# A change to a kernel

A Trainium2 kernel in Tile for eight cores. Each change is traced through the code before it is run; then its result is given, and at the end why.

## The inputs

From the reference program:

~~~python
D_MODEL = 1024
BATCH = 1
SEQ = 256
DEPTH = 1
D_MIX = D_MODEL
D_POOL = D_MIX // 2
POOL_WINDOWS = (2, 4, 8, 16)
N_POOL_GROUPS = len(POOL_WINDOWS)
POOL_GROUP = D_POOL // N_POOL_GROUPS
D_ATTN = D_MIX - D_POOL
HEAD_DIM = 64
N_HEADS = D_ATTN // HEAD_DIM
DILATED_PATTERNS = ((128, 1), (512, 4), (2048, 16))
Q_BLOCK = 128
N_EXPERTS = 32
TOP_K = 4
D_EXPERT = D_MODEL
SWIGLU_LIMIT = 7.0
SWIGLU_ALPHA = 1.702
EPS = 1e-5
NEG_INF = -1e30
kernel_name = 'hybrid_pool_dilated_attn_moe'
_drawn_inputs = setup_float32
def setup_float32(seed: int = 0) -> dict:
    key = jax.random.key(0)
    ks = jax.random.split(key, 14)
    f32 = jnp.float32
    d_in = D_POOL + 3 * D_ATTN
    nrm = lambda k, shape, scale: jax.random.normal(k, shape, f32) * scale
    return {
        'x': nrm(ks[0], (BATCH, SEQ, D_MODEL), 1.0),
        'g_mix': 1.0 + nrm(ks[1], (DEPTH, D_MODEL), 0.02),
        'w_in': nrm(ks[2], (DEPTH, D_MODEL, d_in), D_MODEL ** -0.5),
        'w_pool': nrm(ks[3], (DEPTH, N_POOL_GROUPS, POOL_GROUP, POOL_GROUP), POOL_GROUP ** -0.5),
        'pool_scale': 1.0 + nrm(ks[4], (DEPTH, D_POOL), 0.02),
        'w_out': nrm(ks[5], (DEPTH, D_MIX, D_MODEL), D_MIX ** -0.5),
        'g_ffn': 1.0 + nrm(ks[6], (DEPTH, D_MODEL), 0.02),
        'w_router': nrm(ks[7], (DEPTH, D_MODEL, N_EXPERTS), D_MODEL ** -0.5),
        'b_router': nrm(ks[8], (DEPTH, N_EXPERTS), 0.01),
        'w_gu': nrm(ks[9], (DEPTH, N_EXPERTS, D_MODEL, 2 * D_EXPERT), D_MODEL ** -0.5),
        'b_gu': nrm(ks[10], (DEPTH, N_EXPERTS, 2 * D_EXPERT), 0.01),
        'w_down': nrm(ks[11], (DEPTH, N_EXPERTS, D_EXPERT, D_MODEL), D_EXPERT ** -0.5),
        'b_down': nrm(ks[12], (DEPTH, N_EXPERTS, D_MODEL), 0.01),
        'g_final': 1.0 + nrm(ks[13], (D_MODEL,), 0.02),
    }
def setup_float32(seed=0):
    import zlib
    import numpy as np
    out = dict(_drawn_inputs(seed))
    spreads = {}
    factors = {'b_gu': 8.0, 'b_down': 8.0, 'g_final': 2.745}
    for name, (base, spread) in spreads.items():
        noise = np.random.default_rng([zlib.crc32(name.encode()), seed]).standard_normal(out[name].shape)
        drawn = base * np.exp(spread * noise) if base else spread * noise
        out[name] = __import__('jax').numpy.asarray(drawn.astype(out[name].dtype))
    for name, factor in factors.items():
        out[name] = (out[name] * factor).astype(out[name].dtype)
    return out
def setup_inputs():
    return {k: jnp.asarray(v).astype(jnp.bfloat16) for k, v in setup_float32(0).items()}
~~~

## The kernel

This version passes the check below. Parts that the changes do not touch are left out, as marked.

~~~python
import numpy as np
import ml_dtypes
import concourse.bass as bass
import concourse.tile as tile
from concourse import mybir
BF = mybir.dt.bfloat16
F16 = mybir.dt.float16
F32 = mybir.dt.float32
ALU = mybir.AluOpType
ACTF = mybir.ActivationFunctionType
AX = mybir.AxisListType
I32 = mybir.dt.int32
EPS = 1e-5
C = 64
NB = 256 // C
NE = 4
PACE = 4
WARM = 24
PACE_FROM, PACE_TO = 4, 40
HALF_FROM, HALF_TO = 3, 20
D = 1024
CA = 768
LAST_DOWN = [(q * 256, q * 256 + 256, k0, k0 + 4) for q in range(3) for k0 in (0, 4)] + [(CA, D, 0, 4), (CA, D, 4, 6), (CA, D, 6, 7), (CA, D, 7, 8)]
AB = ("core_a", "core_b")
A8 = ("core_a", "core_b", "hbm")
GROUPS = [list(range(8))]
def input_shard_spec():
    return {
        "w_in": (None, "hbm", AB),
        "g_mix": (None, "hbm"),
        "w_pool": (None, AB, "hbm", None),
        "pool_scale": (None, AB),
        "w_gu": (None, A8, None, None),
        "b_gu": (None, A8, None),
        "w_down": (None, A8, None, None),
        "b_down": (None, A8, None),
    }
def _bf(a):
    return np.ascontiguousarray(a.astype(ml_dtypes.bfloat16))
def _consts():
    row = np.zeros((8, 512))
    for c in range(8):
        w = (2, 4, 8, 16)[c // 2]
        row[c, 0:256] = 1.0 / np.minimum(np.arange(256) + 1, w)
        row[c, 256:384] = 1.0 / w
        row[c, 384] = w
    return _bf(row)
def kernel(tc, ins, outs):
# ... lines 49 to 59 left out
    with contextlib.ExitStack() as st:
        pool = lambda name, **k: st.enter_context(tc.tile_pool(name=name, **k))
        const = pool("const", bufs=1)
        wpool = pool("wts", bufs=1)
        x1h = const.tile([32, 2, D], BF, name="x1h")
        blk = const.tile([128, 32], F32, name="blk")
        hxf = const.tile([128, 2, D // 2 + 32], F32, name="hxf")
        hx = hxf[:].bitcast(BF)
        nhalf = const.tile([128, 2], F32, name="nhalf")
        ident = const.tile([128, 128], BF, name="ident")
        ones = const.tile([128, 128], BF, name="ones")
        upper = const.tile([128, 128], BF, name="upper")
        iota_t = const.tile([128, 256], F32, name="iota_t")
        s1 = contextlib.ExitStack()
        ph = s1.enter_context(tc.tile_pool(name="ph1", bufs=1))
        H = D // 2
        gv = ph.tile([4, 128], BF, name="gv")
        gv2 = ph.tile([9, 128], BF, name="gv2")
        x_sb = ph.tile([128, 2, H], BF, name="x_sb")
        w_in_sb = ph.tile([128, 4, H], BF, name="w_in_sb")
# ... lines 80 to 85 left out
        x_own = ph.tile([32, D], BF, name="x_own")
        wo_sb = ph.tile([128, 2, D], BF, name="wo_sb")
        wrow = ph.tile([1, 512], BF, name="wrow")
        nc.gpsimd.memset(ones[:], 1.0)
        nc.gpsimd.affine_select(out=ident[:], in_=ones[:], pattern=[[-1, 128]], compare_op=ALU.is_equal, fill=0.0, base=0, channel_multiplier=1)
        dist = ph.tile([128, 384], I32, name="dist")
        nc.gpsimd.iota(dist[:, 0:128], pattern=[[-1, 128]], base=0, channel_multiplier=1)
        nc.gpsimd.iota(dist[:, 128:384], pattern=[[-1, 256]], base=128, channel_multiplier=1)
        dT = ph.tile([128, 384], I32, name="dT")
# ... lines 95 to 97 left out
        onesf = ph.tile([128, 128], F32, name="onesf")
        nc.gpsimd.memset(onesf[:], 1.0)
        identf = ph.tile([128, 128], F32, name="identf")
        nc.gpsimd.affine_select(out=identf[:], in_=onesf[:], pattern=[[-1, 128]], compare_op=ALU.is_equal, fill=0.0, base=0, channel_multiplier=1)
        epsf = ph.tile([128, 1], F32, name="epsf")
        nc.gpsimd.memset(epsf[:], EPS)
        def follow(op, *deps):
            for dep in deps:
                tc.add_manual_dep(op.ins, dep.ins.name, mybir.DependencyInfo(mybir.DependencyClass.Sync, mybir.DependencyReason.DATA), reason="order of issue")
            return op
        wchunks, wdmas = [0], []
        def wload(src, shape, name):
            t = wpool.tile(shape, BF, name=name, tag="w", bufs=28)
# ... lines 111 to 115 left out
            for o_, i_ in parts:
                d = nc.sync.dma_start(out=o_, in_=i_)
                n = len(wdmas)
                if PACE_FROM <= n < PACE_TO:
                    tc.add_manual_dep(
# ... lines 121 to 143 left out
        def load_down(e, pieces=None):
            src = w_down[e].rearrange("(k p) f -> p k f", p=128)
            if pieces is None:
                wd_t[e] = [wload(src[:, 2 * h : 2 * h + 2, :], [128, 2, D], f"wd{e}_{h}") for h in range(4)]
            else:
                for c0, c1_, k0, k1 in pieces:
                    wd_t.setdefault(e, []).append(wload(src[:, k0:k1, c0:c1_], [128, k1 - k0, c1_ - c0], f"wd{e}_{c0}_{k0}"))
# ... lines 151 to 162 left out
        wp_sb = ph.tile([64, 128], BF, name="wp_sb")
        wr_sb = ph.tile([128, 8, 32], BF, name="wr_sb")
        gw = ph.tile([128, 8], BF, name="gw")
        br_sb = ph.tile([32, 32], BF, name="br_sb")
        bgu = const.tile([8, NE, 2, 128], BF, name="bgu")
        bdn = const.tile([NE, D], BF, name="bdn")
        oh = const.tile([8, 512], BF, name="oh")
        ohq = const.tile([4, 128], BF, name="ohq")
        g4 = const.tile([4, 256], BF, name="g4")
        gfin = const.tile([128, 256], BF, name="gfin")
        def small_loads(pj_done):
# ... lines 174 to 177 left out
            follow(nc.gpsimd.dma_start(out=bgu[:], in_=ins["b_gu"][0].rearrange("e (g j f) -> j e g f", g=2, j=8)), pj_done)
            follow(nc.gpsimd.dma_start(out=bdn[:], in_=ins["b_down"][0]), pj_done)
            follow(nc.gpsimd.dma_start(out=g4[:], in_=ins["g_final"][:].rearrange("(q c) -> q c", q=4)), pj_done)
            follow(nc.gpsimd.affine_select(out=upper[:], in_=ones[:], pattern=[[1, 128]], compare_op=ALU.is_gt, fill=0.0, base=0, channel_multiplier=-1), pj_done)
            follow(nc.gpsimd.iota(iota_t[:], pattern=[[1, 256]], base=1, channel_multiplier=0, allow_small_or_imprecise_dtypes=True), pj_done)
            follow(nc.gpsimd.affine_select(out=oh[:].rearrange("p (j c) -> p j c", j=8), in_=ones[0:8, 0:64].unsqueeze(1).to_broadcast([8, 8, 64]), pattern=[[-1, 8], [0, 64]], compare_op=ALU.is_equal, fill=0.0, base=0, channel_multiplier=1), pj_done)
            follow(nc.gpsimd.affine_select(out=ohq[:].rearrange("p (q c) -> p q c", q=4), in_=ones[0:4, :].rearrange("p (q c) -> p q c", q=4), pattern=[[-1, 4], [0, 32]], compare_op=ALU.is_equal, fill=0.0, base=0, channel_multiplier=1), pj_done)
            d16 = ph.tile([128, 128], I32, name="d16")
            follow(nc.gpsimd.iota(d16[:], pattern=[[-1, 128]], base=128, channel_multiplier=1), pj_done)
            m16 = ph.tile([128, 16], I32, name="m16")
            nc.vector.tensor_scalar(out=m16[:], in0=d16[:, 0:16], scalar1=15, scalar2=None, op0=ALU.bitwise_and)
            m32 = ph.tile([128, 32], I32, name="m32")
            nc.vector.tensor_scalar(out=m32[:], in0=d16[:, 0:32], scalar1=31, scalar2=None, op0=ALU.bitwise_and)
            nc.vector.tensor_scalar(out=blk[:], in0=m32[:], scalar1=0.0, scalar2=None, op0=ALU.is_equal)
            nc.gpsimd.memset(sel_t[:], 0.0)
            for o_ in (0, 48):
                nc.vector.tensor_scalar(out=sel_t[:, o_ : o_ + 16], in0=m16[:], scalar1=0.0, scalar2=None, op0=ALU.is_equal)
        ident = ident[:]
        sel_t = const.tile([128, 64], BF, name="sel_t")
        sel = sel_t[:]
        with s1:
            ps = s1.enter_context(tc.tile_pool(name="ps1", bufs=1, space=bass.MemoryType.PSUM))
            cnt0 = ph.tile([128, 384], BF, name="cnt0")
            nc.vector.tensor_scalar(out=cnt0[:], in0=dist[:], scalar1=128.0, scalar2=None, op0=ALU.is_le)
            early = None
            for m in (3, 15):
                dm = ph.tile([128, 384], I32, name=f"dm{m}")
                early = nc.vector.tensor_scalar(out=dm[:], in0=dist[:], scalar1=m, scalar2=None, op0=ALU.bitwise_and)
                cm = ph.tile([128, 384], BF, name=f"cm{m}")
# ... lines 207 to 210 left out
            warm_ps = ps.tile([128, 512], F32, name="warm_ps", tag="warm")
            line = [None]
            def pin(mm):
                if line[0] is not None:
                    follow(mm, line[0])
                line[0] = mm
            def fill(n):
                for _ in range(n):
                    pin(nc.tensor.matmul(warm_ps[:].rearrange("p (r c) -> p r c", r=4), lhsT=ones[:], rhs=ones[:].unsqueeze(1).to_broadcast([128, 4, 128]), start=True, stop=True))
            for _ in range(WARM):
                nc.tensor.matmul(warm_ps[:, 0:128], lhsT=ones[:], rhs=ones[:], start=True, stop=True)
            gv_ps = ps.tile([128, 4], BF, name="gv_ps", tag="pm")
            nc.tensor.transpose(gv_ps[:], gv[0:4, :], ident[0:4, 0:4])
            gmix = ph.tile([128, 4], F32, name="gmix")
            follow(nc.vector.tensor_copy(out=gmix[:], in_=gv_ps[:]), early)
            ss = ph.tile([128, 2], F32, name="ss")
            junk0 = ph.tile([128, H], BF, name="junk0", tag="junk0")
            junk1 = ph.tile([128, H], BF, name="junk1", tag="junk1")
            nc.scalar.activation(out=junk0[:], in_=x_sb[:, 0, :], func=ACTF.Square, scale=1.0 / 32, accum_out=ss[:, 0:1])
            sq1 = nc.vector.scalar_tensor_tensor(out=junk1[:], in0=x_sb[:, 1, :], scalar=1.0 / D, in1=x_sb[:, 1, :], op0=ALU.mult, op1=ALU.mult, accum_out=ss[:, 1:2])
            follow(sq1, early)
            xT = ph.tile([128, 4, 256], F16, name="xT")
            pt = ps.tile([128, 4, 256], BF, name="pt", tag="pt0")
# ... lines 234 to 236 left out
            for k in range(4):
                if k % 2 == 0:
                    nc.scalar.activation(out=xT[:, k, :], in_=pt[:, k, :], func=ACTF.Copy, scale=gmix[:, k : k + 1])
                else:
                    nc.vector.tensor_scalar(out=xT[:, k, :], in0=pt[:, k, :], scalar1=gmix[:, k : k + 1], scalar2=None, op0=ALU.mult)
            ssr_ps = ps.tile([2, 128], F32, name="ssr_ps", tag="pm2")
            nc.tensor.transpose(ssr_ps[:], ss[:], identf[:])
            ssrow = ph.tile([2, 128], F32, name="ssrow")
            nc.scalar.copy(out=ssrow[:], in_=ssr_ps[:])
            pj = ph.tile([64, 8, 256], F16, name="pj")
            for b in range(2):
                pj_ps = ps.tile([128, 2, 256], F32, name=f"pj_ps{b}", tag=("pt1", "qk")[b])
# ... lines 249 to 254 left out
            sel4 = ph.tile([4, 2], F32, name="sel4")
            nc.vector.tensor_tensor(out=sel4[:], in0=identf[0:4, 0:2], in1=identf[0:4, 2:4], op=ALU.add)
            recvp = ph.tile([64, 8, 256], F16, name="recvp")
            ssall = ph.tile([16, 128], F32, name="ssall")
            rb = ph.tile([128, 256], F32, name="rb")
            rstd = ph.tile([128, 2], F32, name="rstd")
            with tc.collective(replica_groups=GROUPS, shared_outs=[ssall[:], recvp[:]], sems=2) as cc:
                inc_s = cc.remote_dma_broadcast_einops(ssall[:], ssrow[:], remote_sem=cc.sems[0], repeat="R p c -> S (R p) c")
                inc_p = cc.remote_dma_broadcast_einops(recvp[:], pj[:], remote_sem=cc.sems[1], rearrange="R p S t -> S p R t")
                cc.wait_inc(cc.sems[0], inc_s, acquire=[ssall[:]])
                rc_ps = ps.tile([128, 2], F32, name="rc_ps", tag="pm")
                pin(last_pj)
                fill(4)
                pin(nc.tensor.matmul(rc_ps[:], lhsT=ssall[0:4, :], rhs=sel4[:], start=True, stop=True))
                var = nc.vector.tensor_scalar(out=rstd[:], in0=rc_ps[:], scalar1=EPS, scalar2=None, op0=ALU.add)
                nc.gpsimd.tensor_tensor(out=rstd[:], in0=rstd[:], in1=nhalf[:, 0:2], op=ALU.pow)
                dg = ph.tile([128, 2, 128], F32, name="dg")
                for a in range(2):
                    nc.vector.tensor_scalar(out=dg[:, a, :], in0=ident, scalar1=rstd[:, a : a + 1], scalar2=None, op0=ALU.mult)
                rb_ps = ps.tile([128, 256], F32, name="rb_ps", tag="pm2")
                fill(8)
                pin(nc.tensor.matmul(rb_ps[:], lhsT=onesf[:], rhs=dg[:].rearrange("p a t -> p (a t)"), start=True, stop=True))
                nc.scalar.copy(out=rb[:], in_=rb_ps[:])
                cc.wait_inc(cc.sems[1], inc_p, acquire=[recvp[:]])
            small_loads(pj_done)
            wrg = ph.tile([128, 8, 32], F32, name="wrg")
            follow(nc.gpsimd.tensor_tensor(out=wrg[:], in0=wr_sb[:], in1=gw[:].unsqueeze(2).to_broadcast([128, 8, 32]), op=ALU.mult), pj_done)
            ident16 = ph.tile([128, 128], F16, name="ident16")
            follow(nc.vector.tensor_copy(out=ident16[:], in_=ident), pj_done)
            follow(nc.vector.scalar_tensor_tensor(out=cm15[:], in0=dm15[:], scalar=0.0, in1=cnt0[:], op0=ALU.is_equal, op1=ALU.add), pj_done)
            seen = ph.tile([128, 384], BF, name="seen")
            follow(nc.vector.scalar_tensor_tensor(out=seen[:], in0=dist[:], scalar=0.0, in1=cm15[:], op0=ALU.is_ge, op1=ALU.mult), var)
            mneg = ph.tile([128, 384], BF, name="mneg")
            nc.vector.tensor_scalar(out=mneg[:], in0=seen[:], scalar1=0.0, scalar2=-1e30, op0=ALU.is_equal, op1=ALU.mult)
            gv2_ps = ps.tile([128, 9], BF, name="gv2_ps", tag="pm")
            follow(nc.tensor.transpose(gv2_ps[:], gv2[:, :], ident[0:9, 0:9]), pj_done)
            gcol = const.tile([128, 9], F32, name="gcol")
            follow(nc.vector.tensor_copy(out=gcol[:], in_=gv2_ps[:]), pj_done)
            wr_ps = ps.tile([128, 385], F32, name="wr_ps", tag="pt1")
            follow(nc.tensor.matmul(wr_ps[:], lhsT=ones[0:1, :], rhs=wrow[:, 0:385], start=True, stop=True), pj_done, var)
            zrow = ph.tile([1, 128], BF, name="zrow")
            nc.gpsimd.memset(zrow[:], 0.0)
            qk_ps = ps.tile([128, 256], F32, name="qk_ps", tag="qk")
            for i in range(2):
                for h in range(2):
                    pin(nc.tensor.matmul(qk_ps[i * 64 : i * 64 + 64, :], lhsT=ident[0:64, 0:64], rhs=recvp[:, 2 * (1 + i) + h, :], start=(h == 0), stop=(h == 1)))
            uv_ps = ps.tile([128, 2, 128], F32, name="uv_ps", tag="uv")
# ... lines 302 to 305 left out
            qT = ph.tile([64, 256], F16, name="qT")
            kT = ph.tile([64, 256], F16, name="kT")
            nc.vector.scalar_tensor_tensor(out=qT[:], in0=qk_ps[0:64, :], scalar=0.125, in1=rb[0:64, :], op0=ALU.mult, op1=ALU.mult)
            kt_done = nc.vector.tensor_tensor(out=kT[:], in0=qk_ps[64:128, :], in1=rb[64:128, :], op=ALU.mult)
            uv = ph.tile([128, 2, 128], F16, name="uv")
            for a in range(2):
                nc.scalar.activation(out=uv[:, a, :], in_=uv_ps[:, a, :], func=ACTF.Copy, scale=rstd[:, a : a + 1])
            wcol = ph.tile([128, 1], F32, name="wcol")
            follow(nc.vector.tensor_copy(out=wcol[:], in_=wr_ps[:, 384:385]), kt_done)
            band = ph.tile([128, 384], F16, name="band")
            nc.vector.scalar_tensor_tensor(out=band[:], in0=dT[:], scalar=wcol[:, 0:1], in1=wr_ps[:, 0:384], op0=ALU.is_lt, op1=ALU.mult)
            nc.vector.scalar_tensor_tensor(out=band[:], in0=dT[:], scalar=0.0, in1=band[:], op0=ALU.is_ge, op1=ALU.mult)
            for o_ in (0, 256):
                nc.vector.tensor_tensor(out=band[:, o_ : o_ + 128], in0=band[:, o_ : o_ + 128], in1=ident, op=ALU.subtract)
            s_ps = ps.tile([128, 384], F32, name="s_ps", tag="sps")
# ... lines 321 to 323 left out
            pl_ps = ps.tile([64, 256], F32, name="pl_ps", tag="pm2")
# ... lines 325 to 327 left out
            plT = ph.tile([64, 256], F16, name="plT")
            nc.scalar.copy(out=plT[:], in_=pl_ps[:])
            yp_ps = ps.tile([128, 256], F32, name="yp_ps", tag="pm2")
            pin(nc.tensor.matmul(yp_ps[:], lhsT=wp_sb[:], rhs=plT[:], start=True, stop=True))
            fill(2)
            ypT = ph.tile([128, 256], F16, name="ypT")
            nc.scalar.activation(out=ypT[:], in_=yp_ps[:], func=ACTF.Copy, scale=gcol[:, 8:9])
            part = ph.tile([128, 2, D], F16, name="part")
            pp = {}
            for a in range(2):
                for h in range(2):
                    pp[a, h] = ps.tile([128, 512], F32, name=f"pp{a}{h}", tag=("qk", "uv", "pm", "pt1")[a * 2 + h])
                    pin(nc.tensor.matmul(pp[a, h][:], lhsT=ypT[:, a * 128 : (a + 1) * 128], rhs=wo_sb[:, 0, h * 512 : (h + 1) * 512], start=True, stop=False))
            fill(2)
            nm = ph.tile([128, 2], F32, name="nm")
            l = ph.tile([128, 2], F32, name="l")
            p = ph.tile([128, 384], F32, name="p")
            pc = ph.tile([128, 384], F32, name="pc")
            pn = ph.tile([128, 384], F16, name="pn")
            rng = [(0, 128), (128, 384)]
            for a, (lo_, hi_) in enumerate(rng):
                nc.vector.tensor_reduce(out=nm[:, a : a + 1], in_=s_ps[:, lo_:hi_], axis=AX.X, op=ALU.max, negate=True)
                nc.scalar.activation(out=p[:, lo_:hi_], in_=s_ps[:, lo_:hi_], func=ACTF.Exp, bias=nm[:, a : a + 1], scale=1.0)
                nc.vector.scalar_tensor_tensor(out=pc[:, lo_:hi_], in0=p[:, lo_:hi_], scalar=1.0, in1=seen[:, lo_:hi_], op0=ALU.mult, op1=ALU.mult, accum_out=l[:, a : a + 1])
                nc.vector.reciprocal(out=l[:, a : a + 1], in_=l[:, a : a + 1])
                nc.vector.tensor_scalar(out=pn[:, lo_:hi_], in0=pc[:, lo_:hi_], scalar1=l[:, a : a + 1], scalar2=None, op0=ALU.mult)
            pT_ps = ps.tile([128, 384], F16, name="pT_ps", tag="pt0")
            for b in range(3):
                tr = nc.tensor.transpose(pT_ps[:, b * 128 : (b + 1) * 128], pn[:, b * 128 : (b + 1) * 128], ident16[:])
            pin(tr)
            pT = ph.tile([128, 384], F16, name="pT")
            nc.vector.tensor_copy(out=pT[:], in_=pT_ps[:])
            o_ps = ps.tile([64, 256], F32, name="o_ps", tag="pm2")
            nc.tensor.matmul(o_ps[:], lhsT=uv[:, 0, 64:128], rhs=pT[:, 0:256], start=True, stop=False)
            nc.tensor.matmul(o_ps[:, 128:256], lhsT=uv[:, 1, 64:128], rhs=pT[:, 256:384], start=False, stop=True)
            oT = ph.tile([64, 256], F16, name="oT")
            nc.vector.tensor_copy(out=oT[:], in_=o_ps[:])
            for a in range(2):
                for h in range(2):
                    nc.tensor.matmul(pp[a, h][:], lhsT=oT[:, a * 128 : (a + 1) * 128], rhs=wo_sb[0:64, 1, h * 512 : (h + 1) * 512], start=False, stop=True)
                    if h == 0:
                        nc.vector.tensor_copy(out=part[:, a, h * 512 : (h + 1) * 512], in_=pp[a, h][:])
                    else:
                        nc.scalar.copy(out=part[:, a, h * 512 : (h + 1) * 512], in_=pp[a, h][:])
            recv = ph.tile([128, 2, D], F16, name="recv")
            with tc.collective(replica_groups=GROUPS, shared_outs=[recv[:]], sems=1) as cc:
                (sm,) = cc.sems
                inc = cc.remote_dma_broadcast_einops(recv[:], part[:], remote_sem=sm, rearrange="R (S p) a c -> S (R p) a c")
                cc.wait_inc(sm, inc, acquire=[recv[:]])
            x1_ps = [ps.tile([32, 512], F32, name=f"x1_ps{h}", tag=("qk", "uv")[h]) for h in range(2)]
            x1T_ps = ps.tile([128, 8, 32], F32, name="x1T_ps", tag="pm")
# ... lines 379 to 387 left out
            x1T = ph.tile([128, 8, 32], F32, name="x1T")
            nc.vector.tensor_copy(out=x1T[:], in_=x1T_ps[:])
            sq = ph.tile([128, 8, 32], F32, name="sq")
            nc.scalar.activation(out=sq[:], in_=x1T[:], func=ACTF.Square, scale=1.0 / 32)
            lg_ps = ps.tile([32, 64], F32, name="lg_ps", tag="pm2")
            for k in range(8):
# ... lines 394 to 396 left out
            for h in range(2):
                hs = slice(h * 512, (h + 1) * 512)
                for a in range(2):
                    pin(nc.tensor.matmul(x1_ps[h][:], lhsT=sel[:, a * 32 : (a + 1) * 32], rhs=recv[:, a, hs], start=False, stop=(a == 1)))
            fill(22)
            r2 = ph.tile([32, 1], F32, name="r2")
            nc.vector.tensor_scalar(out=r2[:], in0=lg_ps[:, 32:33], scalar1=EPS, scalar2=None, op0=ALU.add)
            nc.gpsimd.tensor_tensor(out=r2[:], in0=r2[:], in1=nhalf[0:32, 0:1], op=ALU.pow)
            hrowf = ph.tile([32, D // 2 + 32], F32, name="hrowf")
            hrow = hrowf[:].bitcast(BF)
            nc.scalar.activation(out=hrow[:, 0:512], in_=x1_ps[0][:], func=ACTF.Copy, scale=r2[:, 0:1])
            lg = ph.tile([32, 32], F32, name="lg")
            nc.vector.scalar_tensor_tensor(out=lg[:], in0=lg_ps[:, 0:32], scalar=r2[:, 0:1], in1=br_sb[:], op0=ALU.mult, op1=ALU.add)
            m8 = ph.tile([32, 8], F32, name="m8")
            nc.vector.max(out=m8[:], in_=lg[:])
            nm2 = ph.tile([32, 1], F32, name="nm2")
            nc.vector.tensor_scalar(out=nm2[:], in0=m8[:, 0:1], scalar1=-1.0, scalar2=None, op0=ALU.mult)
            eg = ph.tile([32, 32], F32, name="eg")
            nc.scalar.activation(out=eg[:], in_=lg[:], func=ACTF.Exp, bias=nm2[:, 0:1], scale=1.0)
            nc.scalar.activation(out=hrow[:, 512:1024], in_=x1_ps[1][:], func=ACTF.Copy, scale=r2[:, 0:1])
            em = ph.tile([32, 32], F32, name="em")
            sm4 = ph.tile([32, 1], F32, name="sm4")
            nc.vector.scalar_tensor_tensor(out=em[:], in0=lg[:], scalar=m8[:, 3:4], in1=eg[:], op0=ALU.is_ge, op1=ALU.mult, accum_out=sm4[:])
            nc.vector.reciprocal(out=sm4[:], in_=sm4[:])
            rowi = nc.vector.tensor_scalar(out=hrowf[:, D // 2 :], in0=em[:], scalar1=sm4[:, 0:1], scalar2=None, op0=ALU.mult)
            for h in range(2):
                hs = slice(h * 512, (h + 1) * 512)
                xi = nc.vector.tensor_copy(out=x1h[:, 0, hs], in_=x1_ps[h][:])
                tc.add_manual_dep(xi.ins, rowi.ins.name, mybir.DependencyInfo(mybir.DependencyClass.Sync, mybir.DependencyReason.DATA), reason="after the row that is sent")
                nc.vector.tensor_tensor(out=x1h[:, 1, hs], in0=x1_ps[h][:], in1=x1h[:, 0, hs], op=ALU.subtract)
            with tc.collective(replica_groups=GROUPS, shared_outs=[hxf[:]], sems=1) as cc:
                (sm,) = cc.sems
                inc = cc.remote_dma_broadcast_einops(hxf[:], hrowf[:], remote_sem=sm, repeat="R (a p) c -> S (R p) a c", sizes={"a": 2})
                cc.wait_inc(sm, inc, acquire=[hxf[:]])
        mo = pool("moe", bufs=1)
        pm = pool("pmoe", bufs=1, space=bass.MemoryType.PSUM)
        cmb = mo.tile([128, 2, NE], F32, name="cmb")
        nc.vector.tensor_copy(out=cmb[:], in_=hxf[:, :, bass.ds(D // 2 + pid_dve * NE, NE)])
        msk = mo.tile([128, 2, NE], BF, name="msk")
        nc.vector.tensor_scalar(out=msk[:], in0=cmb[:], scalar1=0.0, scalar2=None, op0=ALU.is_gt)
        pos_ps = pm.tile([128, 2, NE], F32, name="pos_ps", tag="G")
        pin(nc.tensor.matmul(pos_ps[:], lhsT=upper[:], rhs=msk[:], start=True, stop=False))
        nc.tensor.matmul(pos_ps[:, 1, :], lhsT=ones[:], rhs=msk[:, 0, :], start=False, stop=True)
        posm = mo.tile([128, 2, NE], F32, name="posm")
        nc.vector.scalar_tensor_tensor(out=posm[:], in0=pos_ps[:], scalar=1.0, in1=msk[:], op0=ALU.add, op1=ALU.mult)
        P = mo.tile([128, 2, NE, C], BF, name="P")
        for a in range(2):
            for e in range(NE):
                nc.vector.tensor_scalar(out=P[:, a, e, :], in0=iota_t[:, 0:C], scalar1=posm[:, a, e : e + 1], scalar2=None, op0=ALU.is_equal)
        cnt_ps = pm.tile([128, NE], F32, name="cnt_ps", tag="L")
        for a in range(2):
            nc.tensor.matmul(cnt_ps[:], lhsT=ones[:], rhs=msk[:, a, :], start=(a == 0), stop=(a == 1))
        cnt_i = const.tile([1, NE], I32, name="cnt_i")
        nc.vector.tensor_scalar(out=cnt_i[:], in0=cnt_ps[0:1, :], scalar1=float(C), scalar2=1.0, op0=ALU.min, op1=ALU.max)
        cnt_r = const.tile([1, NE], I32, name="cnt_r")
        nc.vector.tensor_copy(out=cnt_r[:], in_=cnt_ps[0:1, :])
        cnt_m = const.tile([1, 1], I32, name="cnt_m")
        nc.vector.tensor_reduce(out=cnt_m[:], in_=cnt_ps[0:1, :], axis=AX.X, op=ALU.max)
        cmb16 = mo.tile([128, 2, NE], BF, name="cmb16")
        nc.vector.tensor_copy(out=cmb16[:], in_=cmb[:])
        hg = [mo.tile([128, 2, NE, C], BF, name=f"hg{kk}") for kk in range(4)]
        for kk in range(4):
            gp = pm.tile([128, 2, NE * C], F32, name=f"gp{kk}", tag=f"acc{kk}")
# ... lines 460 to 463 left out
            for k2 in range(2):
                k = kk * 2 + k2
                o_ = hg[kk][:, k2, :, :].rearrange("p e c -> p (e c)")
                if kk % 2 == 0:
                    nc.scalar.activation(out=o_, in_=gp[:, k2, :], func=ACTF.Copy, scale=gcol[:, k : k + 1])
                else:
                    nc.vector.tensor_scalar(out=o_, in0=gp[:, k2, :], scalar1=gcol[:, k : k + 1], scalar2=None, op0=ALU.mult)
        shp = {}
        def shape_for(e):
            v = nc.values_load(cnt_i[0:1, e : e + 1], engines=(mybir.EngineType.PE,), min_val=1, max_val=C, skip_runtime_bounds_check_because="clamped to 1..C when written")
            sr = nc.tensor.shape_register(e)
            nc.tensor.move_shape([sr], [[(1, v)]])
            shp[e] = sr
        PgT_all = mo.tile([128, NE, 2, 128], BF, name="PgT")
        PgT = [PgT_all[:, e, :, :] for e in range(NE)]
        cT = mo.tile([NE, 2, 128], BF, name="cT")
        cols = ((0, 512), (512, CA), (CA, D))
        accs = [pm.tile([128, 2, 256], F32, name=f"acc{b}", tag=f"acc{b}") for b in range(4)]
        def acc(q, a):
            return accs[a if q in (0, 3) else 2 + a][:, q // 2, :]
        def scatter_prep():
            pg = mo.tile([128, 2, NE, 2, C], BF, name="pg")
            tp = pm.tile([128, NE, 2, 128], BF, name="tp", tag="Y1")
            for e in range(NE):
                for a in range(2):
                    nc.vector.tensor_scalar(out=pg[:, a, e, :, :], in0=P[:, a, e, :].unsqueeze(1).to_broadcast([128, 2, C]), scalar1=cmb[:, a, e : e + 1], scalar2=1.0 / 1.702, op0=ALU.mult, op1=ALU.mult)
                    nc.tensor.transpose(tp[:, e, a, :], pg[:, a, e, :, :].rearrange("p d c -> p (d c)"), ident)
            nc.vector.tensor_copy(out=PgT_all[:], in_=tp[:])
            gf_ps = pm.tile([128, 256], F32, name="gf_ps", tag="Y0")
            nc.tensor.matmul(gf_ps[:], lhsT=ohq[:], rhs=g4[:], start=True, stop=True)
            nc.vector.tensor_copy(out=gfin[:], in_=gf_ps[:])
        zero8 = mo.tile([8, 128], BF, name="zero8")
        nc.vector.memset(zero8[:], 0.0)
        def scatter_bias():
            ct_ps = pm.tile([NE, 2, 128], BF, name="ct_ps", tag="Y0")
            for a in range(2):
                nc.tensor.transpose(ct_ps[:, a, :], cmb16[:, a, :], ident)
            nc.vector.tensor_copy(out=cT[:], in_=ct_ps[:])
            for t in accs:
                nc.tensor.matmul(t[:].rearrange("p a c -> p (a c)"), lhsT=zero8[:], rhs=oh[0:8, 0:512], start=True, stop=False)
            for a in range(2):
                for q in range(4):
                    nc.tensor.matmul(acc(q, a), lhsT=cT[:, a, :], rhs=bdn[:, q * 256 : (q + 1) * 256], start=False, stop=False)
        warm = {}
        def keep_warm(w, n, tag="G"):
            if tag not in warm:
                warm[tag] = pm.tile([128, 512], F32, name=f"warm{tag}", tag=tag[0])
            for _ in range(n):
                seq(nc.tensor.matmul(warm[tag][:], lhsT=ident, rhs=w[:, 0:512], start=True, stop=True))
        chain = [None]
        def seq(mm):
            if chain[0] is not None:
                tc.add_manual_dep(mm.ins, chain[0].ins.name, mybir.DependencyInfo(mybir.DependencyClass.Sync, mybir.DependencyReason.DATA), reason="order of arrival")
            chain[0] = mm
        def gate_up(nm, bias, rhs, wts, sh, tags=("G", "L"), after=None):
            G = pm.tile([128, 8 * C], F32, name=f"G{nm}", tag=tags[0])
            L = pm.tile([128, 8 * C], F32, name=f"L{nm}", tag=tags[1])
            for g, t in enumerate((G, L)):
                nc.tensor.matmul(t[:], lhsT=bias[:, g, :], rhs=oh[0:8, 0:512], start=True, stop=False)
            for k in range(8):
                w = wts(k)
                for g, t in enumerate((G, L)):
                    for j in range(8):
                        f0 = (g * 8 + j) * 128
                        o_, r_ = t[:, j * C : (j + 1) * C], rhs(k)
                        if sh is not None:
                            o_, r_ = o_.shape_from_register(sh), r_.shape_from_register(sh)
                        mm = nc.tensor.matmul(o_, lhsT=w[:, f0 : f0 + 128], rhs=r_, start=False, stop=(k == 7 and j == 7))
                        if after is not None and j in (0, 7):
                            seq(mm)
                if after is not None:
                    after(k)
            return swiglu(nm, G, L, "act", 2)
        def swiglu(nm, G, L, tag, bufs):
            act = mo.tile([128, 8, C], BF, name=f"act{nm}", tag=tag, bufs=bufs)
            gc = mo.tile([128, 512], F32, name=f"gc{nm}", tag="gc", bufs=2)
            gs = mo.tile([128, 512], F32, name=f"gs{nm}", tag="gs", bufs=2)
            lc = mo.tile([128, 512], F32, name=f"lc{nm}", tag="lc", bufs=2)
            nc.vector.tensor_scalar(out=gc[:], in0=G[:], scalar1=7.0, scalar2=None, op0=ALU.min)
            nc.scalar.activation(out=gs[:], in_=gc[:], func=ACTF.Silu, scale=1.702)
            if nm == f"{NE - 1}":
                nc.scalar.activation(out=epst[:, 1:2], in_=gs[:, 0:1], func=ACTF.Square)
                nc.scalar.activation(out=epst[:, 1:2], in_=epst[:, 1:2], func=ACTF.Sqrt)
            nc.vector.tensor_scalar(out=lc[:], in0=L[:], scalar1=7.0, scalar2=-7.0, op0=ALU.min, op1=ALU.max)
            nc.vector.scalar_tensor_tensor(out=act[:].rearrange("p j c -> p (j c)"), in0=lc[:], scalar=1.0, in1=gs[:], op0=ALU.add, op1=ALU.mult)
            return act
        def scatter(e, qs, ysb, order):
            for a in range(2):
                for i, q in enumerate(qs):
                    mm = nc.tensor.matmul(acc(q, a), lhsT=PgT[e][:, a, :], rhs=ysb[:, i * 256 : (i + 1) * 256], start=False, stop=False)
                    if order:
                        seq(mm)
        def down(e, tags=("Y0", "Y1")):
            Y = [pm.tile([128, 512], F32, name=f"Y{e}{h}", tag=tags[h]) for h in range(2)]
            ysb = [mo.tile([128, 512], BF, name=f"ysb{e}{h}", tag=f"ysb{h}", bufs=2) for h in range(2)]
            for kk in range(4):
                for h in range(2):
                    for k2 in range(2):
                        nc.tensor.matmul(Y[h][k2 * 64 : k2 * 64 + 64, :], lhsT=acts[e][:, 2 * kk + k2, :], rhs=wd_t[e][kk][:, k2, h * 512 : (h + 1) * 512], start=(kk == 0), stop=(kk == 3))
            nc.scalar.copy(out=ysb[0][:], in_=Y[0][:])
            nc.vector.tensor_copy(out=ysb[1][:], in_=Y[1][:])
            for h in range(2):
                scatter(e, (2 * h, 2 * h + 1), ysb[h], False)
        epst = mo.tile([128, 2], F32, name="epst")
        nc.vector.memset(epst[:], EPS / 4)
        acts = {}
        def gu(e, tags=("G", "L"), after=None):
            shape_for(e)
            acts[e] = gate_up(f"{e}", bgu[:, e, :, :], lambda k: hg[k // 2][:, k % 2, e, :], lambda k: wgu_t[e][k], shp[e], tags, after)
        scatter_bias()
        fb = pool("fb", bufs=1)
        vm = nc.values_load(cnt_m[0:1, 0:1], min_val=0, max_val=256)
        def overflow(e, b, pof, cof, bof, zf):
            Pf = fb.tile([128, 2, C], BF, name="Pf", tag="Pf")
            pgf = fb.tile([128, 2, C], BF, name="pgf", tag="pgf")
            for a in range(2):
                nc.vector.tensor_scalar(out=Pf[:, a, :], in0=iota_t[:, bass.ds(b * C, C)], scalar1=pof[:, a : a + 1], scalar2=None, op0=ALU.is_equal)
                nc.vector.tensor_scalar(out=pgf[:, a, :], in0=Pf[:, a, :], scalar1=cof[:, a : a + 1], scalar2=1.0 / 1.702, op0=ALU.mult, op1=ALU.mult)
            gpf = pm.tile([128, 8, C], F32, name="gpf", tag="Y0")
            for k in range(8):
                for a in range(2):
                    nc.tensor.matmul(gpf[:, k, :], lhsT=hx[:, a, k * 128 : (k + 1) * 128], rhs=Pf[:, a, :], start=(a == 0), stop=(a == 1))
            hgf = fb.tile([128, 8, C], BF, name="hgf", tag="hgf")
            nc.vector.tensor_tensor(out=hgf[:], in0=gpf[:], in1=gcol[:, 0:8].unsqueeze(2).to_broadcast([128, 8, C]), op=ALU.mult)
            tpf = pm.tile([C, 2, 128], BF, name="tpf", tag="Y1")
            for a in range(2):
                nc.tensor.transpose(tpf[:, a, :], pgf[:, a, :], ident)
            PgTf = fb.tile([C, 2, 128], BF, name="PgTf", tag="PgTf")
            nc.vector.tensor_copy(out=PgTf[:], in_=tpf[:])
            GL = [pm.tile([128, 8 * C], F32, name=f"{n}f", tag=n) for n in "GL"]
            for g in range(2):
                nc.tensor.matmul(GL[g][:], lhsT=bof[:, g, :], rhs=oh[0:8, 0:512], start=True, stop=True)
            with tc.For_i(0, 8) as k:
                wf = fb.tile([128, 2 * D], BF, name="wgf", tag="wf")
# ... lines 598 to 602 left out
            Y = [pm.tile([C, 512], F32, name=f"Yf{h}", tag=f"Y{h}") for h in range(2)]
            for h in range(2):
                nc.tensor.matmul(Y[h][:], lhsT=zf[:], rhs=oh[0:8, 0:512], start=True, stop=True)
            with tc.For_i(0, 8) as k:
                wf = fb.tile([128, D], BF, name="wdf", tag="wf")
# ... lines 608 to 610 left out
            yf = fb.tile([C, D], BF, name="yf", tag="yf")
# ... lines 612 to 616 left out
        with tc.If(vm > C, preferred_fallthrough_block=False):
            zf = fb.tile([8, C], BF, name="zf", tag="zf")
            nc.vector.memset(zf[:], 0.0)
            with tc.For_i(0, NE) as ev:
                ve = nc.values_load(cnt_r[0:1, bass.ds(ev, 1)], min_val=0, max_val=256)
                pof = fb.tile([128, 2], F32, name="pof", tag="pof")
                nc.vector.tensor_copy(out=pof[:].unsqueeze(2), in_=posm[:, :, bass.ds(ev, 1)])
                cof = fb.tile([128, 2], F32, name="cof", tag="cof")
                nc.vector.tensor_copy(out=cof[:].unsqueeze(2), in_=cmb[:, :, bass.ds(ev, 1)])
                bof = fb.tile([8, 2, 128], BF, name="bof", tag="bof")
# ... lines 627 to 630 left out
        BANKS = (("G", "L"), ("Y0", "Y1"))
# ... lines 632 to 638 left out
        def down2(h, kk):
            e2 = NE - 2
            if kk == 0:
                Y2[h] = pm.tile([128, 512], F32, name=f"Y2{h}", tag="GL"[h])
                ysb2[h] = mo.tile([128, 512], BF, name=f"ysb2{h}", tag=f"ysb{h}", bufs=2)
            for k in range(4 * kk, 4 * kk + 4):
                seq(nc.tensor.matmul(Y2[h][k % 2 * 64 : k % 2 * 64 + 64, :], lhsT=acts[e2][:, k, :], rhs=wd_t[e2][2 * h + kk][:, k % 4, :], start=(k < 2), stop=(k > 5)))
            if kk == 1:
                nc.scalar.copy(out=ysb2[h][:], in_=Y2[h][:])
        def after(k):
            if k == 4:
                down2(0, 0)
                down2(0, 1)
            elif k == 5:
                scatter(NE - 2, (0, 1), ysb2[0], True)
            elif k == 6:
                down2(1, 0)
            elif k == 7:
                down2(1, 1)
# ... lines 658 to 660 left out
        p2 = [mo.tile([128, 2, c1_ - c0], BF, name=f"p2{i}") for i, (c0, c1_) in enumerate(cols)]
        recv2 = [mo.tile([128, 2, c1_ - c0], BF, name=f"recv2{i}") for i, (c0, c1_) in enumerate(cols)]
        wl = wd_t[e]
        def wk(q, k):
            if q < 3:
                return wl[2 * q + k // 4][:, k % 4, :]
            return wl[6][:, k, :] if k < 4 else wl[7][:, k - 4, :] if k < 6 else wl[k + 2][:, 0, :]
        actT = mo.tile([C, 2, 128], BF, name="actT")
        act_tok = mo.tile([128, 2, 256], BF, name="act_tok")
        def transpose_act():
            aT_ps = pm.tile([C, 2, 128], BF, name="aT_ps", tag="Y0")
            for k in range(2):
                seq(nc.tensor.transpose(aT_ps[:, k, :], act[:, 6 + k, :], ident))
            nc.vector.tensor_copy(out=actT[:], in_=aT_ps[:])
        def spread_act():
            at_ps = pm.tile([128, 2, 256], F32, name="at_ps", tag="Y1")
            for k in range(2):
                seq(nc.tensor.matmul(at_ps[:, k, :], lhsT=actT[:, k, :], rhs=PgT[e][0:C, :, :].rearrange("p a t -> p (a t)"), start=True, stop=True))
            nc.vector.tensor_copy(out=act_tok[:], in_=at_ps[:])
        yl = [mo.tile([128, 256], BF, name=f"yl{q}") for q in range(4)]
        Yl = {}
        def y_part(qs, ks, last):
            for q in qs:
                if q not in Yl:
                    Yl[q] = pm.tile([128, 256], F32, name=f"Y3{q}", tag=("G", "L", "Y0", "Y1")[q])
            for k in ks:
                r0 = k % 2 * 64
                for q in qs:
                    seq(nc.tensor.matmul(Yl[q][r0 : r0 + 64, :], lhsT=act[:, k, :], rhs=wk(q, k), start=(k < 2), stop=(k + 2 > last)))
            if k == last:
                for q in qs:
                    if q % 2 == 0:
                        nc.scalar.copy(out=yl[q][:], in_=Yl[q][:])
                    else:
                        nc.vector.tensor_copy(out=yl[q][:], in_=Yl[q][:])
        def a_part(q, halves=(0, 1)):
            for a in halves:
                seq(nc.tensor.matmul(acc(q, a), lhsT=PgT[e][:, a, :], rhs=yl[q][:], start=False, stop=True, skip_group_check=(q > 1)))
        def tok_part(k, halves=(0, 1)):
            for a in halves:
                seq(nc.tensor.matmul(acc(3, a), lhsT=act_tok[:, k - 6, a * 128 : (a + 1) * 128], rhs=wk(3, k), start=False, stop=False, skip_group_check=True))
        def send(q):
            i, c0 = (0, q * 256) if q < 2 else (q - 1, 0)
            s_, v_ = (1, 0) if q == 3 else (0, 1)
            nc.scalar.copy(out=p2[i][:, s_, c0 : c0 + 256], in_=acc(q, s_))
            nc.vector.tensor_copy(out=p2[i][:, v_, c0 : c0 + 256], in_=acc(q, v_))
        transpose_act()
        y_part((0,), range(8), 7)
        scatter(NE - 2, (2, 3), ysb2[1], True)
        for q in range(1, 4):
            last = 7 if q < 3 else 5
            y_part((q,), range(0, 4), last)
            if q == 3:
                y_part((q,), range(4, last + 1), last)
            a_part(q - 1)
            send(q - 1)
            if q < 3:
                y_part((q,), range(4, last + 1), last)
            if q == 1:
                spread_act()
        tok_part(6)
        for a in range(2):
            tok_part(7, (a,))
            a_part(3, (a,))
        send(3)
        x2 = [pm.tile([64, 256], F32, name=f"x2{h}", tag=("L", "Y0")[h]) for h in range(2)]
        x2q = [x2[q // 2][q % 2 * 32 : q % 2 * 32 + 32, :] for q in range(4)]
        def own_rows(q):
            for i in range(2):
                seq(nc.tensor.matmul(x2q[q], lhsT=ident[0:32, 0:32], rhs=x1h[:, i, q * 256 : q * 256 + 256], start=(i == 0), stop=False, skip_group_check=True))
        own_rows(0)
        own_rows(1)
        ss_ps = pm.tile([32, 1], F32, name="ss_ps", tag="G")
        jf = [mo.tile([64, 256], BF, name=f"jf{h}") for h in range(2)]
        s3 = mo.tile([64, 2], F32, name="s3")
        sd = mo.tile([32, 1], F32, name="sd")
        xr = [mo.tile([64, 256], BF, name="xr0"), mo.tile([32, 256], BF, name="xr1"), mo.tile([32, 256], BF, name="xr2")]
        og = [mo.tile([128, 2, 2, 256], BF, name="og0"), mo.tile([128, 2, 256], BF, name="og1"), mo.tile([128, 2, 256], BF, name="og2")]
        sdall = mo.tile([128, 2], F32, name="sdall")
        rsall = mo.tile([128, 2], F32, name="rsall")
        gather = dict(repeat="R (n p) c -> S (R p) (n c)")
        with tc.collective(replica_groups=GROUPS, shared_outs=[t[:] for t in recv2 + og + [sdall]], sems=7) as cc:
            incs = [cc.remote_dma_broadcast_einops(recv2[i][:], p2[i][:], remote_sem=cc.sems[i], rearrange="R (S p) a c -> S (R p) a c") for i in range(3)]
            def add(q):
                i, c0 = (0, q * 256) if q < 2 else (q - 1, 0)
                if q != 1:
                    cc.wait_inc(cc.sems[i], incs[i], acquire=[recv2[i][:]])
                for a in range(2):
                    seq(nc.tensor.matmul(x2q[q], lhsT=sel[:, a * 32 : a * 32 + 32], rhs=recv2[i][:, a, c0 : c0 + 256], start=False, stop=(a == 1), skip_group_check=True))
            def spread(i):
                n = 4 if i == 0 else 2
                src = x2[0][:] if i == 0 else x2q[1 + i]
                g0 = (0, 64, 96)[i]
                nc.vector.tensor_tensor(out=xr[i][:], in0=src, in1=gfin[g0 : g0 + 16 * n, :], op=ALU.mult)
                dst = og[i][:].rearrange("p q a c -> p (q a c)") if i == 0 else og[i][:].rearrange("p a c -> p (a c)")
                return lambda: cc.remote_dma_broadcast_einops(dst, xr[i][:], remote_sem=cc.sems[3 + i], sizes={"n": n}, **gather)
            add(0)
            add(1)
            go = spread(0)
            nc.scalar.activation(out=jf[0][:], in_=x2[0][:], func=ACTF.Square, scale=1.0 / 32, accum_out=s3[:, 0:1])
            inc_og = [go()]
            own_rows(2)
            own_rows(3)
            seq(nc.tensor.matmul(ss_ps[:], lhsT=blk[:], rhs=epst[:, 0:1], start=True, stop=False))
            add(2)
            inc_og.append(spread(1)())
            add(3)
            nc.scalar.activation(out=jf[1][:], in_=x2[1][:], func=ACTF.Square, scale=1.0 / 32, accum_out=s3[:, 1:2])
            go = spread(2)
            for h in range(2):
                seq(nc.tensor.matmul(ss_ps[:], lhsT=blk[0:64, :], rhs=s3[:, h : h + 1], start=False, stop=(h == 1)))
            nc.scalar.activation(out=sd[:], in_=ss_ps[:], func=ACTF.Sqrt)
            inc_rs = cc.remote_dma_broadcast_einops(sdall[:], sd[:], remote_sem=cc.sems[6], sizes={"n": 2}, **gather)
            inc_og.append(go())
            cc.wait_inc(cc.sems[3], inc_og[0], acquire=[og[0][:]])
            cc.wait_inc(cc.sems[4], inc_og[1], acquire=[og[1][:]])
            cc.wait_inc(cc.sems[6], inc_rs, acquire=[sdall[:]])
            cc.wait_inc(cc.sems[5], inc_og[2], acquire=[og[2][:]])
        nc.vector.reciprocal(out=rsall[:], in_=sdall[:])
        os_ = mo.tile([128, 2, 4, 256], BF, name="os")
        for h in range(2):
            for a in range(2):
                parts = [(os_[:, a, 0:2, :], og[0][:, :, a, :])] if h == 0 else [(os_[:, a, 1 + i, :], og[i][:, a, :]) for i in (1, 2)]
                for o_, i_ in parts:
                    nc.vector.tensor_scalar(out=o_, in0=i_, scalar1=rsall[:, a : a + 1], scalar2=None, op0=ALU.mult)
                (nc.sync, nc.scalar)[a].dma_start(out=out[0, a * 128 : a * 128 + 128, h * 512 : h * 512 + 512], in_=os_[:, a, 2 * h : 2 * h + 2, :].rearrange("p q c -> p (q c)"))
~~~

## The check

Each version is built for the chip and then run in the instruction-level simulator with its race detector on. The run must end, and the outputs must be finite and agree with the reference within bounds. A version can fail by a data race, a semaphore race, a deadlock, NaN or inf, wrong values, a read of memory that it has not written, or a refusal by the build. The simulator fills memory that was never written with NaN and refuses most reads of bytes that still belong to an earlier tile. Tile gives a tile its slot at its first write; tiles of one tag take their slots in the order in which the code first writes them, while other ready work may be reordered; a deadlock over slots is found when the kernel is built.

## Change 1, to the kernel above

~~~diff
--- before.py
+++ after.py
@@ -723,18 +723,19 @@
             tok_part(7, (a,))
             a_part(3, (a,))
         send(3)
-        x2 = [pm.tile([64, 256], F32, name=f"x2{h}", tag=("L", "Y0")[h]) for h in range(2)]
-        x2q = [x2[q // 2][q % 2 * 32 : q % 2 * 32 + 32, :] for q in range(4)]
+        x2 = [pm.tile([128, 256], F32, name=f"x2{i}", tag=("L", "Y0", "Y1")[i]) for i in range(3)]
+        x2r = (slice(0, 64), slice(64, 96), slice(96, 128))
+        x2q = [x2[max(q - 1, 0)][q * 32 : q * 32 + 32, :] for q in range(4)]
         def own_rows(q):
             for i in range(2):
                 seq(nc.tensor.matmul(x2q[q], lhsT=ident[0:32, 0:32], rhs=x1h[:, i, q * 256 : q * 256 + 256], start=(i == 0), stop=False, skip_group_check=True))
         own_rows(0)
         own_rows(1)
         ss_ps = pm.tile([32, 1], F32, name="ss_ps", tag="G")
-        jf = [mo.tile([64, 256], BF, name=f"jf{h}") for h in range(2)]
-        s3 = mo.tile([64, 2], F32, name="s3")
+        jf = [mo.tile([128, 256], BF, name=f"jf{i}") for i in range(3)]
+        s3 = [mo.tile([128, 1], F32, name=f"s3{i}") for i in range(3)]
         sd = mo.tile([32, 1], F32, name="sd")
-        xr = [mo.tile([64, 256], BF, name="xr0"), mo.tile([32, 256], BF, name="xr1"), mo.tile([32, 256], BF, name="xr2")]
+        xr = [mo.tile([128, 256], BF, name=f"xr{i}") for i in range(3)]
         og = [mo.tile([128, 2, 2, 256], BF, name="og0"), mo.tile([128, 2, 256], BF, name="og1"), mo.tile([128, 2, 256], BF, name="og2")]
         sdall = mo.tile([128, 2], F32, name="sdall")
         rsall = mo.tile([128, 2], F32, name="rsall")
@@ -749,26 +750,33 @@
                     seq(nc.tensor.matmul(x2q[q], lhsT=sel[:, a * 32 : a * 32 + 32], rhs=recv2[i][:, a, c0 : c0 + 256], start=False, stop=(a == 1), skip_group_check=True))
             def spread(i):
                 n = 4 if i == 0 else 2
-                src = x2[0][:] if i == 0 else x2q[1 + i]
-                g0 = (0, 64, 96)[i]
-                nc.vector.tensor_tensor(out=xr[i][:], in0=src, in1=gfin[g0 : g0 + 16 * n, :], op=ALU.mult)
+                r_ = x2r[i]
+                nc.vector.tensor_tensor(out=xr[i][r_, :], in0=x2[i][r_, :], in1=gfin[r_, :], op=ALU.mult)
                 dst = og[i][:].rearrange("p q a c -> p (q a c)") if i == 0 else og[i][:].rearrange("p a c -> p (a c)")
-                return lambda: cc.remote_dma_broadcast_einops(dst, xr[i][:], remote_sem=cc.sems[3 + i], sizes={"n": n}, **gather)
+                return lambda: cc.remote_dma_broadcast_einops(dst, xr[i][r_, :], remote_sem=cc.sems[3 + i], sizes={"n": n}, **gather)
+            def square(i):
+                r_ = x2r[i]
+                nc.scalar.activation(out=jf[i][r_, :], in_=x2[i][r_, :], func=ACTF.Square, scale=1.0 / 32, accum_out=s3[i][r_, :])
+            def total(i):
+                r_ = x2r[i]
+                seq(nc.tensor.matmul(ss_ps[:], lhsT=blk[r_, :], rhs=s3[i][r_, :], start=False, stop=(i == 2)))
             add(0)
             add(1)
             go = spread(0)
-            nc.scalar.activation(out=jf[0][:], in_=x2[0][:], func=ACTF.Square, scale=1.0 / 32, accum_out=s3[:, 0:1])
+            square(0)
             inc_og = [go()]
             own_rows(2)
             own_rows(3)
             seq(nc.tensor.matmul(ss_ps[:], lhsT=blk[:], rhs=epst[:, 0:1], start=True, stop=False))
             add(2)
+            square(1)
             inc_og.append(spread(1)())
+            total(0)
             add(3)
-            nc.scalar.activation(out=jf[1][:], in_=x2[1][:], func=ACTF.Square, scale=1.0 / 32, accum_out=s3[:, 1:2])
+            square(2)
             go = spread(2)
-            for h in range(2):
-                seq(nc.tensor.matmul(ss_ps[:], lhsT=blk[0:64, :], rhs=s3[:, h : h + 1], start=False, stop=(h == 1)))
+            total(1)
+            total(2)
             nc.scalar.activation(out=sd[:], in_=ss_ps[:], func=ACTF.Sqrt)
             inc_rs = cc.remote_dma_broadcast_einops(sdall[:], sd[:], remote_sem=cc.sems[6], sizes={"n": 2}, **gather)
             inc_og.append(go())
~~~

### Trace

1. Hunks in order.
   - `x2` goes from two `[64, 256]` F32 PSUM tiles (tags L, Y0) to three `[128, 256]` tiles (tags L, Y0, Y1). `x2r` is new, and `x2q[q]` is re-indexed.
   - `jf` becomes three `[128, 256]` BF tiles, `s3` three `[128, 1]` F32 tiles, and `xr` three `[128, 256]` BF tiles.
   - `spread` uses the partition slice `x2r[i]` for PSUM, gain, output and the sent source.
   - `square(i)` and `total(i)` are new. Three squares replace two, and three closing matmuls into `ss_ps` (tag G) replace two.
   - `square(1)` now follows `add(2)`, and `total(0)` stands before `add(3)`. Semaphores 0 to 6 and their waits are untouched.

2. Indices of `x2q`, from `x2[max(q - 1, 0)][q * 32 : q * 32 + 32, :]`.
   - q=0 gives `x2[0]` rows 0:32, and q=1 gives `x2[0]` rows 32:64.
   - q=2 gives `x2[1]` rows 64:96, and q=3 gives `x2[2]` rows 96:128.
   - `x2r` is 0:64, 64:96, 96:128, so each slice is exactly the rows that `own_rows` and `add` write. Rows outside the slices are never written. `spread` and `square` read only `x2[i][r_, :]`, so no unwritten row is read.

3. PSUM slots. Each tile takes 256 × 4 = 1024 bytes, within one 2048-byte bank.
   - The printed tags are G, L, Y0, Y1 and acc0 to acc3: eight banks, and Y1 already exists. Could Y1 still be in use?
   - Its holders near the end are `at_ps`, then `Yl[3]` from `("G", "L", "Y0", "Y1")[q]`. `Yl[3]` is last read by `nc.vector.tensor_copy(out=yl[q][:], in_=Yl[q][:])` in `y_part((3,), ...)`, ahead of `send(2)` and everything in the hunk.
   - `x2[2]` is first written by `own_rows(3)`, later still. That copy needs only matmuls earlier in the chain, so no slot cycle arises. L, Y0 and G are released by the copies of `Yl[1]`, `Yl[2]` and `Yl[0]` in the same way.

4. Legality of matmul outputs at partitions 64 and 96.
   - For `own_rows(3)`, `lhsT=ident[0:32, 0:32]` and the rhs start at partition 0 and the output at 96, with 32 columns: tile position (0, 96). `add(3)` has K=128 and 32 output columns at 96.
   - The Trainium skill's TensorE page admits start partitions 0/32/64/96 for operands and output, and its 4×4 packing uses all sixteen tiles. Its remark that quadrant 3 is "not supported" belongs to the `xbus_sel` table, a field the same page says moved off the matmul on trn2. No printed line shows a builder rule refusing 96.

5. Accumulation state in the x2 banks.
   - `own_rows` sends `start=(i == 0)`, and for q=0 and q=1 both starts fall in the L bank. A start clears bits only on the written 32-partition quadrants, so q=1 (quadrant 1) leaves q=0 (quadrant 0) intact.
   - q=2 and q=3 now lie in different banks. For each q the order is start, second half of `x1h`, then two `add` matmuls: four contributions, as needed.

6. Legality of the vector and scalar work at offsets.
   - For i=1 the multiply reads PSUM rows 64:96 and `gfin[64:96]` and writes `xr[1]` rows 64:96. There is one PSUM input and one SBUF input. i=2 uses 96:128 throughout, and i=0 uses 0:64.
   - Gain rows: `ohq` selects `g4` row p // 32, so 64:96 holds the third quarter and 96:128 the fourth. These are the columns of q=2 and q=3.
   - `square` puts `jf[i]`, `x2[i]` and the accumulator `s3[i]` on equal partitions.

7. Is the variance sum still complete?
   - `blk` is 1 where `(p - c + 128) & 31 == 0`, that is where p mod 32 equals c, on all 128 rows.
   - The epsilon matmul sums four copies of `EPS / 4` per column. `total(0)` adds rows 0:64 (q=0 and q=1), `total(1)` rows 64:96, and `total(2)` rows 96:128. Each quarter enters once.
   - The scale `1.0 / 32` squared is 1/1024, as required. The start comes only from the epsilon matmul, which precedes all totals, and the stop falls on i=2.

8. Different row tiles writing one bank.
   - `total(0)` has K=64 at row 0, `total(1)` K=32 at row 64, and `total(2)` K=32 at row 96. All write `ss_ps` in bank G, quadrant 0.
   - The PSUM page warns that TensorE writes from different row tiles into one bank and quadrant can collide. Can `total(1)` and `total(2)` overlap?
   - Both pass through `seq`, which adds a `DependencyClass.Sync` edge from the preceding matmul. Also, `total(2)` needs `square(2)`, which reads `x2[2]` after `add(3)`, while `total(1)` needs only `square(1)`. `add(3)`, itself in the chain, separates `total(0)` from `total(1)`. The Sync edge orders the close pair. How the builder lowers that edge on one engine is not printed, so a small doubt remains.

9. Does the earlier `total(0)` create a cycle?
   - The PE chain reads: epsilon matmul, `add(2)`, `total(0)`, `add(3)`, `total(1)`, `total(2)`.
   - `total(0)` waits for `square(0)`, which needs only `add(0)` and `add(1)`. `square(1)` needs `add(2)`, and `square(2)` needs `add(3)`. Every edge points backward in program order.
   - `add(2)` and `add(3)` wait on sems 1 and 2, whose sends are issued at the top of the collective on every core. No core's `p2` send needs a square or a total.

10. Two engines on one PSUM bank.
    - `square(i)` on ScalarE and the multiply in `spread(i)` on VectorE both read `x2[i]`. For i=1 the square is traced first; for i=0 and i=2 the trace differs. All are accesses of two engines to one PSUM tensor, which Tile's bank tracking serializes.
    - `add(3)` writes bank Y1 while readers of `x2[1]` use Y0.

11. The remote sends.
    - `xr[1][64:96]` has 32 rows with `sizes={"n": 2}`, so p=16. The destination rows are 8 × 16 = 128 and its columns 2 × 256 = 512, which fits `og[1]`. i=2 is equal in shape. i=0 has 64 rows, n=4 and 1024 columns.
    - The rows are ordered (n p) inside the slice, so the result mapping is unchanged. The source is an ordinary SBUF slice whose leading dimension steps one partition, and each `xr[i]` has a single writer before its send. `go` binds `r_`, `n` and `dst` per call, so the delayed lambdas keep their own slices.

12. Space. `jf` grows by 512 bytes per partition, `xr` keeps its bytes per partition, and `s3` becomes three small tiles. Growth is under about 1 KiB.

13. Weighing. No fault follows from the printed lines. The riskiest new accesses are the partition-96 matmuls and the row-tile-96 accumulation into `ss_ps`. The first is closed by the permitted start positions, the second by the `seq` edge inside `total`. The forecast is a pass, with residual doubt over a builder refusal of start partition 96.

Verdict before the run: it passes the check (chance of passing: 77 in 100).

### Result

The version failed with a data race.

~~~text
concourse.bass_interp.WorkerRaceCondition: Worker process crashed during simulation: 2 (exit code 1), 3 (exit code 1), 5 (exit code 1), 6 (exit code 1), 7 (exit code 1), 8 (exit code 1)
Worker 2 raised bass_rust.PsumBankConflict: PSUM bank conflict (core 1): PE WRITE(ss_ps_1710) and the earlier PE WRITE(ss_ps_1710) both use PSUM bank 0, partitions 0-31, and nothing orders them: the earlier instruction is PE instruction #1734 and engine PE is only synchronized with PE instructions through #1733. PSUM collision: two Tensor Engine matmuls from different row tiles (stationary operands at SBUF partitions 64 and 96, tiling mode 32x32) write the same PSUM bank quadrant (partitions 0-31 and 0-31) without ordering. The PE array runs different row tiles of one tiling mode concurrently; [cut]
Prior Instruction I-1756 :  PE Matmult wait:S[Activation_88]>=42 out=[dt.float32@ss_ps_1710_set:[[1, 32], [1, 1]]] in=[dt.float32@s31_1715_set+64:[[1, 32], [1, 1]], dt.float32@blk_105_set+2048:[[32, 32], [1, 32]]] start_tensor_calc=False stop_tensor_calc=False tile_size=(32, 32) tile_position=(64, 0)  update:S[PE_88]++1 layer=timed_kernel
Current Instruction I-1757 :  PE Matmult wait:S[Activation_88]>=43 out=[dt.float32@ss_ps_1710_set:[[1, 32], [1, 1]]] in=[dt.float32@s32_1716_set+96:[[1, 32], [1, 1]], dt.float32@blk_105_set+3072:[[32, 32], [1, 32]]] start_tensor_calc=False stop_tensor_calc=True tile_size=(32, 32) tile_position=(96, 0)  update:S[PE_88]++1 layer=timed_kernel
Prior Instruction Traceback:
File "kernel.py", line 778, in kernel
total(1)
File "kernel.py", line 762, in total
seq(nc.tensor.matmul(ss_ps[:], lhsT=blk[r_, :], rhs=s3[i][r_, :], start=False, stop=(i == 2)))
~~~

## Trying a fix

The message, cut after "concurrently;", names two unordered PE writes of `ss_ps` on partitions 0-31. I-1756, PE #1734, is `total(1)` at row tile 64; I-1757 is `total(2)` at row tile 96. `seq` supplies only queue order on PE. The wait of I-1757, Activation >= 43, is for `square(2)`, which follows `add(3)`; hence PE is synchronized through #1733 and not #1734. The slices 64:96 and 96:128 in `total` set this off. A repair must supply one row tile for the close pair. Collecting both sums in one `s3` tile and contracting rows 64:128 at once does so without a wait or zeroing. `total(0)` stays early: the merged matmul waits for `square(2)`, hence for `add(3)` after `total(0)`. No other printed matmul pair shows this slip.

~~~diff
--- before.py
+++ after.py
@@ -734,5 +734,5 @@
         ss_ps = pm.tile([32, 1], F32, name="ss_ps", tag="G")
         jf = [mo.tile([128, 256], BF, name=f"jf{i}") for i in range(3)]
-        s3 = [mo.tile([128, 1], F32, name=f"s3{i}") for i in range(3)]
+        s3 = [mo.tile([128, 1], F32, name=f"s3{i}") for i in range(2)]
         sd = mo.tile([32, 1], F32, name="sd")
         xr = [mo.tile([128, 256], BF, name=f"xr{i}") for i in range(3)]
@@ -757,8 +757,8 @@
             def square(i):
                 r_ = x2r[i]
-                nc.scalar.activation(out=jf[i][r_, :], in_=x2[i][r_, :], func=ACTF.Square, scale=1.0 / 32, accum_out=s3[i][r_, :])
+                nc.scalar.activation(out=jf[i][r_, :], in_=x2[i][r_, :], func=ACTF.Square, scale=1.0 / 32, accum_out=s3[min(i, 1)][r_, :])
             def total(i):
-                r_ = x2r[i]
-                seq(nc.tensor.matmul(ss_ps[:], lhsT=blk[r_, :], rhs=s3[i][r_, :], start=False, stop=(i == 2)))
+                r_ = slice(i * 64, i * 64 + 64)
+                seq(nc.tensor.matmul(ss_ps[:], lhsT=blk[r_, :], rhs=s3[i][r_, :], start=False, stop=(i == 1)))
             add(0)
             add(1)
@@ -777,5 +777,4 @@
             go = spread(2)
             total(1)
-            total(2)
             nc.scalar.activation(out=sd[:], in_=ss_ps[:], func=ACTF.Sqrt)
             inc_rs = cc.remote_dma_broadcast_einops(sdall[:], sd[:], remote_sem=cc.sems[6], sizes={"n": 2}, **gather)
~~~

Only `total(0)` at row 0 and `total(1)` at row 64 remain, each with 64 rows. The second waits for `square(2)`, behind `add(3)`, so the earlier PE write is complete. Squares 1 and 2 fill disjoint halves of rows 64:128, so no unwritten row is read and each quarter is counted once. The new risk is that these totals now share a tiling mode, but the Activation wait should order them. A later hidden fault is less likely. Chance of passing: 88 in 100.

The patched version passed the check.

The run confirms that two 64-row totals pass, and nothing more (it was not run on a chip). The patch cures the fault: the only close pair is now one matmul, and the later total waits for `square(2)`, behind `add(3)` and so behind `total(0)`. It gives up the separate total of the third quarter, which needed only `square(1)` but already stood behind `add(3)` in the chain. The try says that a repair must supply one row tile, and that is too strict: a wait that holds the second write until the first has completed would also serve.

## Why change 1 failed

The deciding rule, from the Trainium skill's PSUM page, is that different row tiles cannot write one bank at the same time, and software must order them. Before the change both closing matmuls used `blk[0:64, :]`, one row tile, so queue order was enough.

On a chip an overlap would do harm: the PSUM page measures silently wrong sums at 1-2 columns. Whether these two would overlap in time is not run.

The trace in hindsight. Step 8 asked the right question and closed it wrongly: "The Sync edge orders the close pair." It assumed without checking that the edge becomes a wait for completion between two instructions on one engine, while noting that the lowering is not printed.

The step itself noted that `total(2)` needs `square(2)`, behind `add(3)`. That dependency does not include `total(1)`, so no path through another engine covered the pair, and the `seq` call alone did not close the question. In the patched version the same dependency does cover the two remaining totals, because `total(0)` stands before `add(3)`.

Step 10 also miscounts: the square is traced first for i=1 and i=2, and only i=0 has the multiply first. Step 13 repeated the false close of step 8 when it called the accumulation into `ss_ps` closed by "the `seq` edge inside `total`". It also placed its residual doubt on a builder refusal at partition 96, but the build went through.

To carry over. When two matmuls write one PSUM bank and quadrant, as the partition slices of a split contraction do, check whether they are different row tiles of one tiling mode. A scheduling edge between adjacent matmuls should not be counted as completion order there.
